# Column order of the TensorE matmuls: moving operand and PSUM output walked in alternating 32-column runs

A Trainium2 kernel in raw Bass, reviewed for correctness before it was run.

## The reference

~~~python
import math
import jax, jax.numpy as jnp
from jax import lax
import numpy as np
D_MODEL = 2048
BATCH = 1
SEQ = 512
DEPTH = 1
A_HEADS = 8
A_HEAD_DIM = 64
A_V_DIM = 2 * A_HEAD_DIM
A_WIDTH = A_HEADS * A_V_DIM
B_HEADS = 8
B_Q_LORA = 512
B_KV_LORA = 512
B_NOPE = 128
B_ROPE = 64
B_V_DIM = 128
B_WIDTH = B_HEADS * B_V_DIM
N_BRANCH = 2
ROPE_THETA = 10000.0
NORM_EPS = 1e-6
SUBLN_EPS = 1e-5
Q_BLOCK = 128
A_Q_COLS = A_HEADS * 2 * A_HEAD_DIM
A_K_COLS = A_HEADS * 2 * A_HEAD_DIM
A_V_COLS = A_WIDTH
A_G_COLS = A_WIDTH
B_CQ_COLS = B_Q_LORA
B_CKV_COLS = B_KV_LORA
B_KR_COLS = B_ROPE
B_G_COLS = B_WIDTH
MERGE_COLS = N_BRANCH * D_MODEL
_SIZES = [A_Q_COLS, A_K_COLS, A_V_COLS, A_G_COLS, B_CQ_COLS, B_CKV_COLS, B_KR_COLS, B_G_COLS, MERGE_COLS]
IN_COLS = sum(_SIZES)
SPLIT_POINTS = [int(v) for v in np.cumsum(_SIZES)[:-1]]
kernel_name = "hybrid_diffattn_mla_gated_encoder"
def _rmsnorm(x, g, eps=NORM_EPS):
    xf = x.astype(jnp.float32)
    y = xf * lax.rsqrt(jnp.mean(xf * xf, axis=-1, keepdims=True) + eps)
    return y.astype(x.dtype) * g
def _lambda_init(layer_idx):
    return 0.8 - 0.6 * math.exp(-0.3 * layer_idx)
def _alibi_slopes(n_heads):
    return jnp.asarray([2.0 ** (-8.0 * (h + 1) / n_heads) for h in range(n_heads)], dtype=jnp.float32)
def _rope_cos_sin(pos):
    half = B_ROPE // 2
    inv = ROPE_THETA ** (-jnp.arange(half, dtype=jnp.float32) / half)
    ang = pos.astype(jnp.float32)[..., None] * inv
    return jnp.cos(ang), jnp.sin(ang)
def _apply_rope(t, cos, sin):
    half = t.shape[-1] // 2
    t1 = t[..., :half].astype(jnp.float32)
    t2 = t[..., half:].astype(jnp.float32)
    out = jnp.concatenate([t1 * cos - t2 * sin, t1 * sin + t2 * cos], axis=-1)
    return out.astype(t.dtype)
def _to_blocks(t):
    b, s = t.shape[0], t.shape[1]
    nb = s // Q_BLOCK
    return t.reshape(b, nb, Q_BLOCK, *t.shape[2:]).swapaxes(0, 1)
def _from_blocks(t):
    nb, b = t.shape[0], t.shape[1]
    return t.swapaxes(0, 1).reshape(b, nb * Q_BLOCK, *t.shape[3:])
def _diff_attention(q1, q2, k1, k2, v, pos_f, lam, slopes):
    scale = A_HEAD_DIM ** -0.5
    def one_block(args):
        qb1, qb2, pb = args
        dist = jnp.abs(pb[:, :, None] - pos_f[:, None, :])
        bias = -slopes[None, :, None, None] * dist[:, None]
        s1 = jnp.einsum('bqhd,bkhd->bhqk', qb1, k1).astype(jnp.float32) * scale + bias
        s2 = jnp.einsum('bqhd,bkhd->bhqk', qb2, k2).astype(jnp.float32) * scale + bias
        p = jax.nn.softmax(s1, axis=-1) - lam * jax.nn.softmax(s2, axis=-1)
        return jnp.einsum('bhqk,bkhe->bqhe', p.astype(v.dtype), v)
    out = lax.map(one_block, (_to_blocks(q1), _to_blocks(q2), _to_blocks(pos_f)))
    return _from_blocks(out)
def _mla_attention(q_nope, q_rope, k_nope, k_rope, v):
    scale = (B_NOPE + B_ROPE) ** -0.5
    def one_block(args):
        qn, qr = args
        s = (jnp.einsum('bqhd,bkhd->bhqk', qn, k_nope)
             + jnp.einsum('bqhr,bkr->bhqk', qr, k_rope)).astype(jnp.float32) * scale
        p = jax.nn.softmax(s, axis=-1)
        return jnp.einsum('bhqk,bkhe->bqhe', p.astype(v.dtype), v)
    out = lax.map(one_block, (_to_blocks(q_nope), _to_blocks(q_rope)))
    return _from_blocks(out)
def setup_inputs(seed: int = 0) -> dict:
    key = jax.random.key(seed)
    ks = jax.random.split(key, 20)
    f32 = jnp.float32
    nrm = lambda k, shape, fan_in: jax.random.normal(k, shape, f32) * (fan_in ** -0.5)
    gain = lambda k, shape: 1.0 + 0.02 * jax.random.normal(k, shape, f32)
    x = jax.random.normal(ks[0], (BATCH, SEQ, D_MODEL), f32)
    offsets = jax.random.randint(ks[1], (BATCH, 1), 0, 1024, dtype=jnp.int32)
    positions = (jnp.arange(SEQ, dtype=jnp.int32)[None, :] + offsets).astype(jnp.int32)
    return {
        "x": x,
        "positions": positions,
        "norm_g": gain(ks[2], (DEPTH, D_MODEL)),
        "w_in": nrm(ks[3], (DEPTH, D_MODEL, IN_COLS), D_MODEL),
        "lam_q1": 0.1 * jax.random.normal(ks[4], (DEPTH, A_HEAD_DIM), f32),
        "lam_k1": 0.1 * jax.random.normal(ks[5], (DEPTH, A_HEAD_DIM), f32),
        "lam_q2": 0.1 * jax.random.normal(ks[6], (DEPTH, A_HEAD_DIM), f32),
        "lam_k2": 0.1 * jax.random.normal(ks[7], (DEPTH, A_HEAD_DIM), f32),
        "a_subln_g": gain(ks[8], (DEPTH, A_V_DIM)),
        "w_oa": nrm(ks[9], (DEPTH, A_WIDTH, D_MODEL), A_WIDTH),
        "q_norm_g": gain(ks[10], (DEPTH, B_Q_LORA)),
        "w_uq": nrm(ks[11], (DEPTH, B_Q_LORA, B_HEADS * (B_NOPE + B_ROPE)), B_Q_LORA),
        "kv_norm_g": gain(ks[12], (DEPTH, B_KV_LORA)),
        "w_ukv": nrm(ks[13], (DEPTH, B_KV_LORA, B_HEADS * (B_NOPE + B_V_DIM)), B_KV_LORA),
        "w_ob": nrm(ks[14], (DEPTH, B_WIDTH, D_MODEL), B_WIDTH),
        "w_out": nrm(ks[15], (DEPTH, D_MODEL, D_MODEL), D_MODEL),
        "final_g": gain(ks[16], (D_MODEL,)),
    }
def reference(x, positions, norm_g, w_in, lam_q1, lam_k1, lam_q2, lam_k2, a_subln_g, w_oa,
              q_norm_g, w_uq, kv_norm_g, w_ukv, w_ob, w_out, final_g):
    b, s, _ = x.shape
    pos_f = positions.astype(jnp.float32)
    slopes = _alibi_slopes(A_HEADS)
    cos, sin = _rope_cos_sin(positions)
    for layer in range(DEPTH):
        lam_init = _lambda_init(layer)
        h = _rmsnorm(x, norm_g[layer])
        proj = h @ w_in[layer]
        aq, ak, av, ag, cq, ckv, kr, bg, mg = jnp.split(proj, SPLIT_POINTS, axis=-1)
        aq = aq.reshape(b, s, A_HEADS, 2, A_HEAD_DIM)
        ak = ak.reshape(b, s, A_HEADS, 2, A_HEAD_DIM)
        av = av.reshape(b, s, A_HEADS, A_V_DIM)
        lam = (jnp.exp(jnp.sum(lam_q1[layer].astype(jnp.float32) * lam_k1[layer].astype(jnp.float32)))
               - jnp.exp(jnp.sum(lam_q2[layer].astype(jnp.float32) * lam_k2[layer].astype(jnp.float32)))
               + lam_init)
        oa = _diff_attention(aq[..., 0, :], aq[..., 1, :], ak[..., 0, :], ak[..., 1, :], av,
                             pos_f, lam, slopes)
        oa = _rmsnorm(oa, a_subln_g[layer], SUBLN_EPS) * (1.0 - lam_init)
        ya = (oa.reshape(b, s, A_WIDTH) * jax.nn.silu(ag)) @ w_oa[layer]
        q = (_rmsnorm(cq, q_norm_g[layer]) @ w_uq[layer]).reshape(b, s, B_HEADS, B_NOPE + B_ROPE)
        kv = (_rmsnorm(ckv, kv_norm_g[layer]) @ w_ukv[layer]).reshape(b, s, B_HEADS, B_NOPE + B_V_DIM)
        q_nope, q_rope = q[..., :B_NOPE], q[..., B_NOPE:]
        k_nope, vb = kv[..., :B_NOPE], kv[..., B_NOPE:]
        q_rope = _apply_rope(q_rope, cos[:, :, None, :], sin[:, :, None, :])
        k_rope = _apply_rope(kr, cos, sin)
        ob = _mla_attention(q_nope, q_rope, k_nope, k_rope, vb)
        yb = (ob.reshape(b, s, B_WIDTH) * jax.nn.silu(bg)) @ w_ob[layer]
        ga, gb = jnp.split(mg, 2, axis=-1)
        merged = jax.nn.sigmoid(ga) * ya + jax.nn.sigmoid(gb) * yb
        x = x + merged @ w_out[layer]
    return _rmsnorm(x, final_g)
_drawn_inputs = setup_inputs
def setup_inputs(seed=0):
    import zlib
    import numpy as np
    out = dict(_drawn_inputs(seed))
    spreads = {}
    factors = {'norm_g': 5.261,
     'lam_k1': 6.959,
     'lam_q2': 7.335,
     'lam_k2': 2.81,
     'a_subln_g': 8.0,
     'q_norm_g': 8.0,
     'kv_norm_g': 8.0,
     'final_g': 2.904}
    for name, (base, spread) in spreads.items():
        noise = np.random.default_rng([zlib.crc32(name.encode()), seed]).standard_normal(out[name].shape)
        drawn = base * np.exp(spread * noise) if base else spread * noise
        out[name] = __import__('jax').numpy.asarray(drawn.astype(out[name].dtype))
    for name, factor in factors.items():
        out[name] = (out[name] * factor).astype(out[name].dtype)
    return out
~~~

## The kernel before

This version passed the check below.

Parts that the change does not touch are left out, as marked.

~~~python
import math
from collections import namedtuple
from contextlib import ExitStack
import concourse.bass as bass
from concourse import mybir
F32 = mybir.dt.float32
F32R = mybir.dt.float32r
I32 = mybir.dt.int32
ALU = mybir.AluOpType
ACT = mybir.ActivationFunctionType
AX_X = mybir.AxisListType.X
P = 128
SEQ, D_MODEL = 512, 2048
TOK = SEQ // P
KT = D_MODEL // P
HEADS = 8
A_DIM, B_NOPE, B_ROPE = 64, 128, 64
LORA = 512
LT = LORA // P
AQ, AK, AV, AG = 0, 1024, 2048, 3072
CQ, CKV, KR, BG, MG = 4096, 4608, 5120, 5184, 6208
A_SCALE = A_DIM ** -0.5
B_SCALE = (B_NOPE + B_ROPE) ** -0.5
LAM_INIT = 0.8 - 0.6 * math.exp(-0.3 * 0)
SLOPE0, SLOPE_RATIO = 2.0 ** (-8.0 / HEADS), 2.0 ** (-8.0 / HEADS)
NORM_EPS, SUBLN_EPS = 1e-6, 1e-5
SLOTS = 4
AHEAD = 2
A_STEPS, C_STEPS, B_STEPS = 6, 8, 4
A_READS = 3
A_READ0 = HEADS * A_READS
C0 = HEADS * A_STEPS
KR_STEP, VB_STEP = 2, 4
C_TURN_AT = (4, 4, 5, 5, 8, 9, 10, 11)
C_TURN_BANK = (2, 3, 4, 5, 2, 3, 2, 3)
VB_COPIES = 2 * 4
B_READS = 3
B_READ0 = A_READ0 + 1
B0 = C0 + C_STEPS
Y0 = B0 + B_STEPS * HEADS - 2
Y_UNITS = [(0, 0), (1, 0), (0, 1), (1, 1), (2, 0), (2, 1), (3, 0), (3, 1)]
U_STEPS = 4
Y_STEPS = U_STEPS * len(Y_UNITS)
Y_END = Y0 + Y_STEPS
TURN_AT = {13: (0, 1), 14: (2, 3), 17: (4, 5), 18: (6, 7), 25: (8, 9), 26: (10, 11)}
TURN_OUT = (12, 13, 14, 15)
GATED_AT = {2: (8, 9), 3: (12,), 4: (10, 11, 13), 5: (14, 15)}
HALF_T, HALF_K = SEQ // 2, KT // 2
M_GROUPS, GROUP = 5, 1024
OUT_G = M_GROUPS
M_RAW, M_HI = 6, 3
OWN_RAW = 4
V_SPLIT = 4
PASSES = [("V0", 0, range(V_SPLIT)), ("V", 0, range(V_SPLIT, HALF_K)), ("V1", 0, range(V_SPLIT))]
PASSES += [(kind, g, range(HALF_K)) for g in range(M_GROUPS) for kind in ("X", "Y")]
L_STEPS = KT // 4
OUT_PASSES = [("C", OUT_G, range(L_STEPS)), ("X", OUT_G, range(HALF_K)), ("Y", OUT_G, range(HALF_K)),
              ("L", OUT_G, range(L_STEPS))]
MID = 512
class MergeStep:
# ... lines 61 to 66 left out
def merge_steps():
    steps, n_sums = [], 0
    for kind, g, ks in PASSES + OUT_PASSES:
        for i in ks:
            n_sums += kind in ("X", "Y")
            steps.append(MergeStep(len(steps), kind, g, i, i == ks[0], i == ks[-1], n_sums))
    n_merge = len(steps) - sum(len(ks) for _, _, ks in OUT_PASSES)
    turn = [0] * M_RAW
    free = [0] * OWN_RAW + [HALF_K + V_SPLIT] * (M_RAW - OWN_RAW)
    for st in steps:
        if st.n == n_merge:
            free = [0] * OWN_RAW + [n_merge + L_STEPS] * (M_RAW - OWN_RAW)
        shared = HALF_K + V_SPLIT <= st.n < n_merge - M_RAW or n_merge + L_STEPS <= st.n < len(steps) - L_STEPS
        slots = range(M_RAW if shared else OWN_RAW)
        if st.n == len(steps) - L_STEPS - 1:
            slots = range(OWN_RAW, M_RAW)
        st.raw = min(slots, key=lambda slot: free[slot])
# ... lines 84 to 90 left out
MERGE, N_MERGE = merge_steps()
OUT0, N_ALL = N_MERGE, len(MERGE)
MID_SPLIT, MID_END = OUT0 + L_STEPS + HALF_K, OUT0 + L_STEPS + 2 * HALF_K
V_STEPS = HALF_K + V_SPLIT
V_HALF = HALF_K - 1
def end_of(kind, g):
    return max(st.n for st in MERGE if st.kind == kind and st.g == g) + 1
FIRST_END = [end_of("X", g) for g in range(M_GROUPS + 1)]
SECOND_END = [end_of("Y", g) for g in range(M_GROUPS + 1)]
SHARED_END = max(st.n for st in MERGE[:N_MERGE] if st.raw >= OWN_RAW) + 1
LATE_AT = (N_MERGE - 3, N_MERGE - 2)
LOW_FIRST = [V_STEPS + i for i in range(4)] + SECOND_END[:M_GROUPS - 1]
LOW_FIRST += [OUT0 + L_STEPS + i for i in range(3)] + [MID_SPLIT]
assert SHARED_END < LATE_AT[0]
UNIT_PAIR = [0, 1, 2, 3, 4, 5, 6, 7, 4, 5, 6, 7, 0, 1, 2, 3]
UNIT_BANK = [2, 3, 4, 5, 6, 7, 4, 5, 6, 7, 4, 5, 6, 7, 4, 5]
EARLY_UNITS = 6
TURN_X_AT = {0: (6,), 1: (7,), 2: (8, 9, 10, 11), 3: (12, 13, 14, 15)}
RAW_AT, SUMS_AT, S12_LO_AT, S34_LO_AT = 4, 5, 6, 7
S12_HI_AT, S34_HI_AT, STORE_A21_AT = 5, 6, 4
C_SQUARE_AT, C_SCALE_AT, C_VAR_AT = (8, 9, 12, 13), (11, 12, 15, 16), (10, 14)
# ... lines 112 to 114 left out
GATED_ORDER = [head for step in sorted(GATED_AT) for head in GATED_AT[step]]
HALVED = (0, 3)
def his_by(n):
    return n + 1 + sum(s <= n for s in HALVED)
WARM_UP, WARM_UP_TURN = 20, 2
ROUND_1 = 1.5 * 2.0 ** 23
ROUND_2048 = 1.5 * 2.0 ** 34
PI_DOWN = 3.1415925
FINAL_STORES = [(1, "last", slice(3 * SEQ, 4 * SEQ)), (2, "start", slice(0, MID))]
X_PARTS = [(0, slice(0, D_MODEL // 2)), (0, slice(D_MODEL // 2, D_MODEL)), (1, slice(0, D_MODEL // 2)),
           (1, slice(D_MODEL // 2, D_MODEL)), (2, slice(0, D_MODEL)), (3, slice(0, D_MODEL))]
X_SPLIT = 2
X_HOME = [2, 3, 0, 1]
HALF_PIECE = SEQ
# ... lines 129 to 145 left out
def hybrid_encoder(nc, x, positions, norm_g, w_in, lam_q1, lam_k1, lam_q2, lam_k2, a_subln_g, w_oa,
                   q_norm_g, w_uq, kv_norm_g, w_ukv, w_ob, w_out, final_g, consts, out):
    ctx = ExitStack()
    with ctx:
        KB = 1024
        base = (nc.sbuf_base + 2 * KB - 1) // (2 * KB) * (2 * KB)
        def at(name, kb, shape, dt=F32):
            return nc.alloc_sbuf_tensor_at(name, shape, dt, offset=base + int(kb * KB))
        def sem(name):
            return ctx.enter_context(nc.semaphore(name))
        h_hi = at("h_hi", 0, [P, KT, SEQ], F32R)
        h_lo = at("h_lo", 32, [P, KT, SEQ], F32R)
        h_raw = at("h_raw", 32, [P, KT, SEQ])
        spare = at("spare", 0, [P, KT, SEQ])
        h_raw1 = at("h_raw1", 144, [P, KT, HALF_T])
        m_raw = at("m_raw", 64, [P, OWN_RAW, 4 * SEQ])
        m_lo = at("m_lo", 64, [P, OWN_RAW, 4 * SEQ], F32R)
# ... lines 163 to 188 left out
        sig = at("sig", 48, [P, 2, TOK, SEQ])
        mg_lo = at("mg_lo", 64, [P, KT, SEQ], F32R)
        mg_hi = at("mg_hi", 128, [P, KT, SEQ], F32R)
        gb_hl = at("gb_hl", 160, [P, HEADS, 2, SEQ], F32R)
        part = at("part", 192, [P, TOK, SEQ])
# ... lines 194 to 271 left out
        duo = [ctx.enter_context(nc.psum_tensor(f"duo{i}", [P, 2 * SEQ], F32)) for i in range(4)]
# ... lines 273 to 279 left out
        c_d = nc.dram_tensor("compressed", (SEQ, 2 * LORA), F32, kind="Internal").ap()
        v_d = nc.dram_tensor("values", (SEQ, HEADS * P), F32, kind="Internal").ap()
        a21_d = nc.dram_tensor("h_part", (P, HALF_K * HALF_T), F32, kind="Internal").ap()
        start_d = nc.dram_tensor("start_columns", (SEQ, MID), F32, kind="Internal").ap()
        sig_d = nc.dram_tensor("gates", (SEQ, 2 * D_MODEL), F32, kind="Internal").ap()
        ACC = bank[0:2]
        SC = bank[2:6]
        TR = bank[6]
        OB = bank[7]
# ... lines 289 to 358 left out
        LOW, HIGH = slice(0, 64), slice(64, P)
        BH = HEADS
        def b_banks(pair):
            return (ACC[1], ACC[0]) if pair[1] == LOW else (ACC[0], ACC[1])
        LAST_PAIR = (HEADS // 2 - 1, HIGH)
# ... lines 364 to 380 left out
        L_BANK = [6, 7, 0, 1]
# ... lines 382 to 389 left out
        def _(sp):
# ... lines 391 to 480 left out
            def gates_in(u):
# ... lines 482 to 485 left out
                sp.dma_start(sig[:, u % 2, :, :], sig_d[:, col:col + SEQ].rearrange("(t p) c -> p t c", p=P)
                             ).then_inc(sig_in[u % 2], 16)
            def residual(dst, cols, done):
                sp.dma_start(dst[:, :, :], x[0, :, cols].rearrange("(t p) c -> p t c", p=P)).then_inc(done, 16)
            def out_loads():
                for n in range(OUT0, N_ALL):
# ... lines 492 to 581 left out
            for t in range(TOK):
                for n, part_name, cols in FINAL_STORES:
                    sp.wait_ge(scaled_v, t * 2 + n)
                    part_of = {"last": last_x, "start": start}[part_name]
                    sp.dma_start(out[0, t * P:(t + 1) * P, cols], part_of[:, t, :]).then_inc(stored, 16)
            sp.wait_ge(stored, 16 * TOK * (len(FINAL_STORES) + 1))
        @block.gpsimd
        def _(pool):
# ... lines 590 to 592 left out
            pool.memset(eps_t, SUBLN_EPS).then_inc(ones_set, 1)
            pool.memset(ones_sq[:, :].bitcast(F32), 1.0).then_inc(ones_set, 1)
            pool.wait_ge(ones_set, 5)
            def rsqrt(dst, src, ready, n, done):
                pool.wait_ge(ready, n)
                pool.tensor_tensor(dst, src, mhalf[:, 0:src.shape[1]], ALU.pow).then_inc(done, 1)
            for t in range(TOK):
                rsqrt(x_rstd[:, t:t + 1], x_var[:, t:t + 1], x_var_ready, t + 1, x_rstd_ready)
# ... lines 601 to 603 left out
            pool.wait_ge(c11_ready, M_GROUPS)
            pool.memset(ka_lo[HIGH, 0, :].bitcast(F32), 0.0).then_inc(zeros_set, 1)
            pool.wait_ge(zeros_set, 1)
            pool.memset(ka_lo[LOW, 1, :].bitcast(F32), 0.0).then_inc(zeros_set, 1)
            pool.wait_ge(zeros_set, 2)
            def halve(h, t):
# ... lines 610 to 622 left out
        def _(act):
# ... lines 624 to 746 left out
            def s34_hi_of(j, place=h_place):
                act.wait_ge(s3_ready, 2 * place.turn + j + 1)
                act.wait_ge(s4_ready, 2 * place.turn + j + 1)
                if place.turn:
                    act.wait_ge(m_turned, KT)
                ks = slice(4 * j, 4 * j + 4)
                act.activation(place.s34_hi[:, ks, :, :], place.s34_raw[:, ks, :, :], ACT.Copy).then_inc(s34_hi_ready, 1)
# ... lines 754 to 799 left out
            def keep_start(t):
# ... lines 801 to 808 left out
                act.dma_start(start_d[t * P:(t + 1) * P, :], o_keep[:, t % 2, :]).then_inc(start_out[t % 2], 16)
            def block_out(buf, g, low, right, done):
                cols = group_cols(g, right) if g else slice(right * SEQ, (right + 1) * SEQ)
                act.dma_start((sig_d if g else v_d)[low * HALF_T:(low + 1) * HALF_T, cols].rearrange(
                    "(j p) c -> p j c", p=P), buf[:, :].rearrange("p (j c) -> p j c", j=2)).then_inc(done, 16)
            def gate11(g):
                act.wait_ge(a_full, 2 * g + 2)
# ... lines 816 to 902 left out
            def squares(h):
# ... lines 904 to 907 left out
                act.wait_ge(o_squared, h)
                act.activation(vT_hi[:, :], vT[:, :], ACT.Copy).then_inc(o_square_hi, 1)
            def logarithm(h):
                act.wait_ge(o_summed, h)
                act.activation(vT[:, :], TR[:, :], ACT.Ln, bias=eps_t, scale=1.0 / P).then_inc(o_log_ready, 1)
            def root(h):
                act.wait_ge(o_log_ready, h)
                act.activation(vT[:, :], vT[:, :], ACT.Exp, scale=-0.5).then_inc(o_rstd_ready, 1)
            def a_step(s, head, cur, prev):
# ... lines 917 to 925 left out
                if s == 2 and cur:
                    act.wait_ge(used, h * A_STEPS + 2)
                    if prev:
                        act.wait_ge(scored, tile_no(h, 0) - 1)
                    for m, rows64 in enumerate((LOW, HIGH)):
                        last = act.activation(qa[rows64, m, :], own[rows64, :], ACT.Copy)
# ... lines 932 to 936 left out
                if s == 4 and cur:
                    act.wait_ge(used, h * A_STEPS + 4)
                    if prev:
                        act.wait_ge(scored, tile_no(h, 0) - 1)
                    for m, rows64 in enumerate((LOW, HIGH)):
                        for half in (LOW, HIGH):
# ... lines 943 to 980 left out
            def rope_his(i):
                act.wait_ge(rope_done, i + 1)
                if i == 0:
                    act.activation(kr_hi[:, :], rope_in[:, :], ACT.Copy).then_inc(rope_hi, 1)
            for s in range(C_STEPS):
                if s == VB_STEP:
# ... lines 987 to 990 left out
                for q in (2 * s, 2 * s + 1):
# ... lines 992 to 1000 left out
                    if q == 2 * VB_STEP:
                        act.wait_ge(used, C0 + KR_STEP + 2)
                        act.activation(rope_sw[LOW, :], ACC[1][HIGH, :], ACT.Copy).then_inc(kr_moved, 1)
                    if q == 2 * VB_STEP + 2:
                        act.wait_ge(kr_summed, 1)
# ... lines 1006 to 1010 left out
            def b_step(s, h, pair, cur, prev):
                H = h + BH
# ... lines 1013 to 1025 left out
                if s == 1 and cur:
# ... lines 1027 to 1031 left out
                    act.wait_ge(used, h * B_STEPS + (B0 + 2))
                    act.wait_ge(scored, tile_no(H, 0) - 1)
                    act.activation(k_hl[:, 0, :], b_banks(pair)[1][:, :], ACT.Copy).then_inc(proj_hi, 1)
                if s == 2 and cur:
                    act.wait_ge(rope_done, pair[0] + 2)
                    if prev:
                        act.wait_ge(scored, tile_no(H, 0) - 1)
                    act.activation(qr_hl[pair[1], :], rope_in[pair[1], :], ACT.Copy).then_inc(rope_hi, 1)
                if s == 3 and cur:
                    exp_b(H, 0, False)
# ... lines 1042 to 1078 left out
            for s in range(Y_STEPS):
# ... lines 1080 to 1091 left out
                if s == 2:
                    act.wait_ge(scored, tile_no(2 * HEADS - 1, 3))
                    act.wait_ge(acc_read, B_READS * (HEADS - 1) + B_READ0 + 1)
                if s == 3:
# ... lines 1096 to 1146 left out
        def _(dve):
# ... lines 1148 to 1165 left out
            def max_a(head, t, first):
                n = tile_no(head, t)
                dve.wait_ge(scored, n)
                if not first:
                    dve.wait_ge(dist_halved, n - TOK)
# ... lines 1171 to 1196 left out
            def max_b(head, t):
                n = tile_no(head, t)
                dve.wait_ge(scored, n)
                dve.reduce_max(mx[:, t:t + 1], SC[t][:, :], AX_X).then_inc(max_taken, 1)
                dve.wait_ge(max_taken, n)
# ... lines 1202 to 1235 left out
            def norm_tile(t):
# ... lines 1237 to 1250 left out
                else:
                    norm_x(t, slice(0, D_MODEL // 2))
                    norm_x(t, slice(D_MODEL // 2, D_MODEL))
            def part_lo(st, p0, p1, done):
                dve.tensor_tensor(lo_of(st, p0, p1), raw_of(st, p0, p1), hi_of(st, p0, p1).bitcast(F32),
                                  ALU.subtract).then_inc(done, 1)
            def merge_lo(n):
                st = MERGE[n]
# ... lines 1259 to 1294 left out
            def whole_of(j, place=h_place):
# ... lines 1296 to 1300 left out
                else:
                    dve.wait_ge(h_lo_ready, len(UNIT_PAIR))
                ks = slice(4 * j, 4 * j + 4)
                low = slice(HALF_K + 4 * j, HALF_K + 4 * j + 4)
# ... lines 1305 to 1310 left out
            def sums_of(j, place=h_place):
# ... lines 1312 to 1314 left out
                done = 2 * place.turn + j + 1
                dve.wait_ge(h_raw_ready, 4 * done)
                dve.tensor_tensor(s1, a21, a22, ALU.add).then_inc(s1_ready, 1)
                dve.wait_ge(s1_ready, done)
                dve.tensor_tensor(s2, s1, a11, ALU.subtract).then_inc(s2_ready, 1)
                dve.wait_ge(s2_ready, done)
                dve.tensor_tensor(a12, a12, s2, ALU.subtract).then_inc(s4_ready, 1)
                dve.tensor_tensor(a11, a11, a21, ALU.subtract).then_inc(s3_ready, 1)
# ... lines 1323 to 1579 left out
            for s in range(C_STEPS):
# ... lines 1581 to 1595 left out
                if s == 4:
                    dve.wait_ge(kr_moved, 1)
                    dve.tensor_tensor(kr_sum[LOW, :], ACC[1][LOW, :], rope_sw[LOW, :], ALU.add).then_inc(acc_read, 1)
                    dve.wait_ge(acc_read, A_READ0 + 1)
                    dve.tensor_copy(kr_sum[HIGH, :], kr_sum[LOW, :]).then_inc(kr_summed, 1)
                if s == 5:
                    rotate(0, kr_sum, kr_turned)
# ... lines 1603 to 1608 left out
            def b_step(s, h, pair, cur, prev):
                H = h + BH
# ... lines 1611 to 1645 left out
            def b_head(h, pair, prev):
                for s in range(B_STEPS):
                    half = s + AHEAD == B_STEPS + 1 or s + AHEAD == B_STEPS and pair[1] == LOW
                    if s == 1 and not prev:
                        proj_split_lo(q_hl, b_banks(pair)[0], BH * 2 + 1)
                    if s or prev:
                        split_lo(Piece(B0 + s + AHEAD, h, B_STEPS), HALF_PIECE if half else 2 * HALF_PIECE)
                    b_step(s, h, pair, True, prev)
                    if not s and not prev:
                        split_lo(Piece(B0 + s + AHEAD, h, B_STEPS), HALF_PIECE if half else 2 * HALF_PIECE)
            b_head(0, (0, LOW), False)
            with dve.Fori(0, HEADS // 2 - 1) as i:
                b_head(i * 2 + 1, (i, HIGH), True)
                b_head(i * 2 + 2, (i + 1, LOW), True)
            last = HEADS - 1
            def quarter_lo(i):
# ... lines 1662 to 1726 left out
            for n in range(OUT0, MID_END):
# ... lines 1728 to 1731 left out
                if n == OUT0:
                    read_unit(len(Y_UNITS) - 1)
                if n < MID_END - 1 and n not in LOW_FIRST:
                    merge_lo(n + 1)
# ... lines 1736 to 1768 left out
                part_of = mid[:, t:t + 2, c * SEQ:(c + 1) * SEQ]
                dve.tensor_tensor(part_of, part_of, block_of_c[:, :, :], ALU.add).then_inc(x_added, 1)
            dve.wait_ge(fg_in, 16)
            for t in range(TOK):
                dve.wait_ge(f_squared, t + 1)
                dve.tensor_tensor(start[:, t, :], start[:, t, :], fg[:, 0:MID], ALU.mult).then_inc(gained, 1)
            for t in range(TOK):
                dve.wait_ge(f_squared, TOK + t + 1)
                dve.tensor_tensor(mid[:, t, :], mid[:, t, :], fg[:, MID:3 * SEQ], ALU.mult).then_inc(gained, 1)
            dve.tensor_tensor(f_sum[:, :], f_ss[:, 0:TOK], f_ss[:, TOK:2 * TOK], ALU.add).then_inc(f_sum_ready, 1)
            dve.wait_ge(f_sum_ready, 1)
            dve.tensor_scalar(f_sum[:, :], f_sum[:, :], 1.0 / D_MODEL, NORM_EPS, ALU.mult, ALU.add).then_inc(f_sum_ready, 1)
            dve.wait_ge(f_sum_ready, 2)
            def add_x(t):
                dve.wait_ge(chunk_done, (TOK - 1) + t + 1)
                dve.wait_ge(last_in, 16)
                dve.tensor_tensor(last_x[:, t, :], bank[L_BANK[t]][:, :], last_x[:, t, :], ALU.add).then_inc(x_added, 1)
            def variance(t):
                dve.wait_ge(f_squared, 2 * TOK + t + 1)
                dve.scalar_tensor_tensor(f_var[:, t:t + 1], f_ss[:, 2 * TOK + t:2 * TOK + t + 1], 1.0 / D_MODEL,
                                         f_sum[:, t:t + 1], ALU.mult, ALU.add).then_inc(f_var_ready, 1)
            def scale_v(t):
                dve.wait_ge(gained, TOK)
                dve.wait_ge(f_rstd_ready, t + 1)
                dve.scalar_tensor_tensor(last_x[:, t, :], last_x[:, t, :], f_rstd[:, t:t + 1], fg[:, 3 * SEQ:D_MODEL],
                                         ALU.mult, ALU.mult).then_inc(scaled_v, 1)
                dve.tensor_scalar(start[:, t, :], start[:, t, :], f_rstd[:, t:t + 1], None, ALU.mult).then_inc(scaled_v, 1)
            for t in range(TOK):
                add_x(t)
                variance(t)
                scale_v(t)
        @block.tensor
        def _(pe):
            def three(dst, lhs_hi, lhs_lo, rhs_hi, rhs_lo, start, stop, onto=False):
                pe.matmul(dst, lhs_hi, rhs_hi, start=start, stop=False, skip_group_check=onto)
                pe.matmul(dst, lhs_hi, rhs_lo, start=False, stop=False, skip_group_check=onto)
                return pe.matmul(dst, lhs_lo, rhs_hi, start=False, stop=stop, skip_group_check=onto)
            def tile(piece, c0, width=P):
                return w_hi[:, piece.slot, c0:c0 + width], w_lo[:, piece.slot, c0:c0 + width]
            def project(piece, dst, half, halves, rhs_hi, rhs_lo, k0, midway=None):
                pe.wait_ge(lo_ready, piece.after(0))
                for k in range(8):
                    if k == 4 and midway:
                        midway()
                    hi, lo = tile(piece, k * P)
                    last = three(dst[:, :], hi, lo, rhs_hi[:, k0 + k, :], rhs_lo[:, k0 + k, :],
                                 half == 0 and k == 0, half == halves - 1 and k == 7)
                last.then_inc(used, 1)
            def scores_a(head, t, first):
                if t == 0:
                    pe.wait_ge(acc_read, head * A_READS + 2)
                if not first or t >= 2:
                    pe.wait_ge(max_taken, tile_no(head, t) - 2)
                a, b = SC[2 * (t % 2)], SC[2 * (t % 2) + 1]
                q = slice(t * P, (t + 1) * P)
                for m, dst in enumerate((a, b)):
                    pe.matmul(dst[:, :], qa[:, m, q], ka[:, m, :], start=True, stop=False)
                for m, dst in enumerate((a, b)):
                    last = pe.matmul(dst[:, :], qa[:, m, q], ka_lo[:, m, :], start=False, stop=True)
                last.then_inc(scored, 1)
            def scores_b(h, t, prev):
                H = h + BH
                if t == 0:
                    pe.wait_ge(acc_read, h * B_READS + (B_READ0 + 3))
                    pe.wait_ge(rope_lo, h + 2)
                if prev:
                    pe.wait_ge(pt_lo_ready, tile_no(H, t) - TOK)
                elif t == 0:
                    pe.wait_ge(v_kept, TOK + VB_COPIES)
                q = slice(t * P, (t + 1) * P)
                dst = SC[t][:, :]
                pe.matmul(dst, q_hl[:, 0, q], k_hl[:, 0, :], start=True, stop=False)
                pe.matmul(dst, q_hl[:, 0, q], k_hl[:, 1, :], start=False, stop=False)
                pe.matmul(dst, q_hl[:, 1, q], k_hl[:, 0, :], start=False, stop=False)
                pe.matmul(dst, qr_hl[:, q], kr_hi[:, :], start=False, stop=False)
                pe.matmul(dst, qr_hl[:, q], kr_lo[:, :], start=False, stop=True).then_inc(scored, 1)
            def turn(src, dst, done):
                for k in range(TOK):
                    last = pe.transpose(dst[:, k * P:(k + 1) * P], src[:, k * P:(k + 1) * P], ident)
                last.then_inc(done, 1)
            def turn_p_a(head, t):
                pe.wait_ge(p_ready, tile_no(head, t))
                if t:
                    pe.wait_ge(pt_lo_ready, tile_no(head, t) - 1)
                elif not isinstance(head, int) or head > 0:
                    pe.wait_ge(o_normed, head)
                turn(e[:, t % 2, 0, :], TR, p_turned)
            def turn_p_b(head, t):
                pe.wait_ge(p_ready, tile_no(head, t))
                turn(e_b[:, t % 2, :], SC[t], p_turned)
            def pv(head, pair, in_a=False):
                if in_a and pair == 0 and (not isinstance(head, int) or head > 0):
                    pe.wait_ge(o_copied, head)
                pe.wait_ge(pt_lo_ready, tile_no(head, 2 * pair + 1))
                pe.wait_ge(v_lo_ready, head + 1)
                for k in range(TOK):
                    last = three(OB[:, pair * 2 * P:(pair + 1) * 2 * P], v_hl[:, 0, k, :], v_hl[:, 1, k, :],
                                 pt[:, 0, k, :], pt[:, 1, k, :], k == 0, k == TOK - 1)
                last.then_inc(pv_done, 1)
            def feature_sums(done):
                pe.matmul(TR[:, :], ones_sq[:, :], vT_hi[:, :], start=True, stop=False)
                pe.matmul(TR[:, :], ones_sq[:, :], vT_lo[:, :], start=False, stop=True).then_inc(done, 1)
            pe.wait_ge(cst_in, 16)
            pe.wait_ge(ones_set, 5)
            def turn_unit(i, t):
                for j in range(2):
                    k = 2 * UNIT_PAIR[i] + j
                    c = j * HALF_T + (t % 2) * P
                    last = pe.transpose(bank[UNIT_BANK[i]][:, c:c + P], x_tok_in[:, X_HOME[t], k * P:(k + 1) * P], ident)
                return last
            def turn_whole(i):
                pe.wait_ge(h_lo_ready, i - 3)
                if i == 8:
                    pe.wait_ge(x_normed, TOK + 1)
                half = 2 * (i >= 8)
                turn_unit(i, half)
                turn_unit(i, half + 1).then_inc(x_turned, 1)
            for _ in range(WARM_UP):
                pe.matmul(bank[0][:, 0:P], ident, ident, start=True, stop=True)
            pe.wait_ge(x_normed, 1)
            for i in range(EARLY_UNITS):
                turn_unit(i, 0)
            for _ in range(WARM_UP_TURN):
                pe.matmul(bank[0][:, 0:P], ident, ident, start=True, stop=True)
            for i in range(EARLY_UNITS):
                pe.wait_ge(x_normed, 2 if i < HALF_K // 2 else 3)
                turn_unit(i, 1).then_inc(x_turned, 1)
            def block_of(place, which, k, j):
                if which in ("S1", "S2", "S3", "S4"):
                    i = int(which[1]) - 1
                    c = slice(j * P, (j + 1) * P)
                    high, low = ((place.s12_hi, place.s12_lo), (place.s34_hi, place.s34_lo))[i // 2]
                    return high[:, k, i % 2, c], low[:, k, i % 2, c]
                k0, t0 = {"A11": (0, 0), "A12": (HALF_K, 0), "A22": (HALF_K, HALF_T)}[which]
                c = slice(t0 + j * P, t0 + (j + 1) * P)
                return place.hi[:, k0 + k, c], place.lo[:, k0 + k, c]
            def product(st, duo_no, which, part_no, onto=False):
                place = place_of(st.g)
                dst = place.duos["ABCD".index(duo_no)]
                w_high, w_low = hi_of(st, part_no, part_no + 1), lo_of(st, part_no, part_no + 1)
                for j in range(2):
                    hi, lo = block_of(place, which, st.k, j)
                    last = three(dst[:, j * SEQ:(j + 1) * SEQ], hi, lo, w_high, w_low,
                                 st.first and not onto, st.final, onto)
                return last
            def start_columns(st):
                if st.k < KT // 4 - 1:
                    pe.wait_ge(mg_lo_ready, 4 * st.k + 4)
                else:
                    pe.wait_ge(mg_lo_ready, KT)
                for t in range(TOK):
                    if st.first:
                        pe.wait_ge(y_read, TOK * 6 + t + 1)
                    q = slice(t * P, (t + 1) * P)
                    for j in range(4):
                        kt = 4 * st.k + j
                        last = three(bank[t][:, :], mg_hi[:, kt, q], mg_lo[:, kt, q], hi_of(st, j, j + 1),
                                     lo_of(st, j, j + 1), kt == 0, kt == KT - 1)
                    if st.final and t < TOK - 1:
                        last.then_inc(chunk_done, 1)
                return last
            def values(st, half):
                i = st.k
                if half == 0:
                    pe.wait_ge(h_lo_ready, i + 1)
                    first_k, last_k = 0, KT - 1
                else:
                    if st.n == V_SPLIT:
                        pe.wait_ge(h_lo_ready, len(UNIT_PAIR))
                    first_k, last_k = 2 * V_SPLIT, 2 * V_SPLIT - 1
                for j in range(2):
# ... lines 1940 to 1944 left out
                    for t in (2 * half, 2 * half + 1):
# ... lines 1946 to 1948 left out
                        for c in range(2):
                            if st.n == 0 and j == 0 and t == 0:
                                pe.wait_ge(m_lo_first, c + 1)
                            w_high, w_low = hi_of(st, 2 * j + c, 2 * j + c + 1), lo_of(st, 2 * j + c, 2 * j + c + 1)
                            last = three(bank[2 * t + c][:, :], h_hi[:, k, q], h_lo[:, k, q], w_high, w_low,
                                         k == first_k, k == last_k)
                return last
# ... lines 1956 to 2080 left out
            def a_head(head, prev):
                h = head.h
                for s in range(A_STEPS):
# ... lines 2084 to 2089 left out
                    if s == 4 and not prev:
                        pe.wait_ge(c12_ready, M_GROUPS)
                        pe.wait_ge(c21_ready, M_GROUPS)
                        pe.wait_ge(c22_ready, M_GROUPS)
                        pe.wait_ge(zeros_set, 2)
                    dst = ACC[head.own if g != 1 else 1 - head.own]
                    project(head.piece(s), dst, s % 2, 2, h_hi, h_lo, 8 * (s % 2),
                            lambda: a_extras(2 * s, h, True, prev))
                    a_extras(2 * s + 1, h, True, prev)
            a_head(Head(0, 0), False)
            a_head(Head(1, A_STEPS), True)
            with pe.Fori(0, HEADS // 2 - 1) as i:
                for head in pair_of_heads(i):
                    a_head(head, True)
            def turn_c(i):
                j, k = i // LT, i % LT
                pe.wait_ge(c_in[j], 16)
                if i < LT:
                    pe.wait_ge(max_taken, HEADS * TOK)
                else:
                    pe.wait_ge(c_lo_ready, i - 1)
                for t in range(TOK):
                    last = pe.transpose(bank[C_TURN_BANK[i]][:, t * P:(t + 1) * P], c_tok[:, j, t, k * P:(k + 1) * P], ident)
                last.then_inc(c_turned, 1)
            def rotary_keys(s):
                piece = Piece(C0 + s)
                pe.wait_ge(lo_ready, piece.after(0))
                for k in range(8):
                    if k == 4:
                        tail(2 * s)
                    kt = 8 * (s % 2) + k
                    both = w_hi[:, piece.slot, k * P:(k + 1) * P]
                    high = w_hi[:, piece.slot, k * P:k * P + B_ROPE]
                    if kt == 0:
                        pe.matmul(ACC[1][:, :], both, h_hi[:, kt, :], start=True, stop=False)
                    last = pe.matmul(ACC[1][LOW, :], high, h_lo[:, kt, :], start=False, stop=False)
                    if kt:
                        last = pe.matmul(ACC[1][:, :], both, h_hi[:, kt, :], start=False, stop=kt == KT - 1)
                last.then_inc(used, 1)
            def tail(q):
                if q < 2 * A_STEPS:
                    a_extras(q, HEADS, False, True)
                for i in range(2 * LT):
                    if C_TURN_AT[i] == q:
                        turn_c(i)
            def token_values(g):
                pieces = [Piece(C0 + VB_STEP + 2 * g + half) for half in range(2)]
                for t in range(TOK):
                    j = g * TOK + t
                    if j == 0:
                        pe.wait_ge(c_lo_ready, LT)
                        pe.wait_ge(max_taken, HEADS * TOK)
                    if j >= 2:
                        pe.wait_ge(v_kept, TOK + j - 1)
                    q = slice(t * P, (t + 1) * P)
                    for kt in range(LT):
                        if t == 0 and kt % 2 == 0:
                            pe.wait_ge(lo_ready, pieces[kt // 2].after(0))
                        hi, lo = tile(pieces[kt // 2], kt % 2 * SEQ, SEQ)
                        last = three(SC[2 + j % 2][:, :], c_hi[:, kt, q], c_lo[:, kt, q], hi, lo, kt == 0, kt == LT - 1)
                        if t == TOK - 1 and kt % 2:
                            last.then_inc(used, 1)
                    if t < TOK - 1:
                        last.then_inc(v_full, 1)
                    tail(2 * VB_STEP + j)
            for s in range(VB_STEP):
                if s == 0:
                    pe.wait_ge(acc_read, A_READ0 - 1)
                if s == KR_STEP:
                    pe.wait_ge(acc_read, A_READ0)
                if s < KR_STEP:
                    project(Piece(C0 + s), ACC[s // 2], s % 2, 2, h_hi, h_lo, 8 * (s % 2), lambda: tail(2 * s))
                else:
                    rotary_keys(s)
# ... lines 2164 to 2172 left out
            def b_extras(s, h, pair, cur, prev):
                H = h + BH
# ... lines 2175 to 2189 left out
            def b_up(h, pair, prev):
# ... lines 2191 to 2193 left out
                if not prev:
                    pe.wait_ge(c_lo_ready, 2 * LT)
                    pe.wait_ge(o_normed, HEADS)
                if pair[1] == LOW:
                    if prev:
                        pe.wait_ge(rope_cos, pair[0])
                    up(piece, P, TR, 1).then_inc(rope_up, 1)
                pe.wait_ge(acc_read, g - 1)
                up(piece, 0, b_banks(pair)[0], 1, 2 * P if pair[1] == LOW else P).then_inc(used, 1)
                b_extras(0, h, pair, True, prev)
                piece = Piece(B0 + 1, h, B_STEPS)
# ... lines 2205 to 2208 left out
            def b_gate(h, pair, prev):
                for s in range(2):
                    if s == 0:
                        pe.wait_ge(acc_read, h * B_READS + (B_READ0 + 2))
                    project(Piece(B0 + 2 + s, h, B_STEPS), b_banks(pair)[0], s, 2, h_hi, h_lo, 8 * s)
                    b_extras(2 + s, h, pair, True, prev)
            b_up(0, (0, LOW), False)
            b_gate(0, (0, LOW), False)
            with pe.Fori(0, HEADS // 2 - 1) as i:
                b_up(i * 2 + 1, (i, HIGH), True)
                b_gate(i * 2 + 1, (i, HIGH), True)
                b_up(i * 2 + 2, (i + 1, LOW), True)
                b_gate(i * 2 + 2, (i + 1, LOW), True)
            last_h = HEADS - 1
            b_up(last_h, LAST_PAIR, True)
# ... lines 2224 to 2297 left out
_INS = ['x', 'positions', 'norm_g', 'w_in', 'lam_q1', 'lam_k1', 'lam_q2', 'lam_k2', 'a_subln_g', 'w_oa',
        'q_norm_g', 'w_uq', 'kv_norm_g', 'w_ukv', 'w_ob', 'w_out', 'final_g']
def kernel(**inputs):
# ... lines 2301 to 2312 left out
    for name, a in [(n, inputs[n]) for n in _INS] + [("consts", consts)]:
        a = _np.ascontiguousarray(a)
        arrays[f"in_{name}_dram"] = a
        args.append(nc.dram_tensor(f"in_{name}_dram", a.shape, _mybir.dt.from_np(a.dtype), kind="ExternalInput").ap())
    args.append(nc.dram_tensor("out_0_dram", (1, SEQ, D_MODEL), _mybir.dt.float32, kind="ExternalOutput").ap())
# ... lines 2318 to 2321 left out
~~~

## The change

Every real product on TensorE now goes through one helper, `multiply`, which views the output and the moving operand through `by_turns`. Instead of streaming columns left to right, a matmul takes `RUN = 32` columns from the first half, then 32 from the second half, and so on. Output and moving operand are permuted identically, so each product lands at the address it had before. Stationary operands, start/stop flags, semaphores and buffers stay as they were.

~~~diff
--- before.py
+++ after.py
@@ -23,8 +23,9 @@
 B_SCALE = (B_NOPE + B_ROPE) ** -0.5
 LAM_INIT = 0.8 - 0.6 * math.exp(-0.3 * 0)
 SLOPE0, SLOPE_RATIO = 2.0 ** (-8.0 / HEADS), 2.0 ** (-8.0 / HEADS)
 NORM_EPS, SUBLN_EPS = 1e-6, 1e-5
+RUN = 32
 SLOTS = 4
 AHEAD = 2
 A_STEPS, C_STEPS, B_STEPS = 6, 8, 4
 A_READS = 3
@@ -1798,12 +1799,20 @@
                 variance(t)
                 scale_v(t)
         @block.tensor
         def _(pe):
+            def by_turns(columns):
+                if len(columns.shape) == 3:
+                    return columns.rearrange("p j (c r) -> p c j r", r=RUN)
+                return columns.rearrange("p (j c r) -> p c j r", j=2, r=RUN)
+            def multiply(dst, lhs, rhs, start, stop, onto=False):
+                return pe.matmul(
+                    by_turns(dst), lhs, by_turns(rhs), start=start, stop=stop, skip_group_check=onto
+                )
             def three(dst, lhs_hi, lhs_lo, rhs_hi, rhs_lo, start, stop, onto=False):
-                pe.matmul(dst, lhs_hi, rhs_hi, start=start, stop=False, skip_group_check=onto)
-                pe.matmul(dst, lhs_hi, rhs_lo, start=False, stop=False, skip_group_check=onto)
-                return pe.matmul(dst, lhs_lo, rhs_hi, start=False, stop=stop, skip_group_check=onto)
+                multiply(dst, lhs_hi, rhs_hi, start=start, stop=False, onto=onto)
+                multiply(dst, lhs_hi, rhs_lo, start=False, stop=False, onto=onto)
+                return multiply(dst, lhs_lo, rhs_hi, start=False, stop=stop, onto=onto)
             def tile(piece, c0, width=P):
                 return w_hi[:, piece.slot, c0:c0 + width], w_lo[:, piece.slot, c0:c0 + width]
             def project(piece, dst, half, halves, rhs_hi, rhs_lo, k0, midway=None):
                 pe.wait_ge(lo_ready, piece.after(0))
@@ -1821,11 +1830,11 @@
                     pe.wait_ge(max_taken, tile_no(head, t) - 2)
                 a, b = SC[2 * (t % 2)], SC[2 * (t % 2) + 1]
                 q = slice(t * P, (t + 1) * P)
                 for m, dst in enumerate((a, b)):
-                    pe.matmul(dst[:, :], qa[:, m, q], ka[:, m, :], start=True, stop=False)
+                    multiply(dst[:, :], qa[:, m, q], ka[:, m, :], start=True, stop=False)
                 for m, dst in enumerate((a, b)):
-                    last = pe.matmul(dst[:, :], qa[:, m, q], ka_lo[:, m, :], start=False, stop=True)
+                    last = multiply(dst[:, :], qa[:, m, q], ka_lo[:, m, :], start=False, stop=True)
                 last.then_inc(scored, 1)
             def scores_b(h, t, prev):
                 H = h + BH
                 if t == 0:
@@ -1836,13 +1845,13 @@
                 elif t == 0:
                     pe.wait_ge(v_kept, TOK + VB_COPIES)
                 q = slice(t * P, (t + 1) * P)
                 dst = SC[t][:, :]
-                pe.matmul(dst, q_hl[:, 0, q], k_hl[:, 0, :], start=True, stop=False)
-                pe.matmul(dst, q_hl[:, 0, q], k_hl[:, 1, :], start=False, stop=False)
-                pe.matmul(dst, q_hl[:, 1, q], k_hl[:, 0, :], start=False, stop=False)
-                pe.matmul(dst, qr_hl[:, q], kr_hi[:, :], start=False, stop=False)
-                pe.matmul(dst, qr_hl[:, q], kr_lo[:, :], start=False, stop=True).then_inc(scored, 1)
+                multiply(dst, q_hl[:, 0, q], k_hl[:, 0, :], start=True, stop=False)
+                multiply(dst, q_hl[:, 0, q], k_hl[:, 1, :], start=False, stop=False)
+                multiply(dst, q_hl[:, 1, q], k_hl[:, 0, :], start=False, stop=False)
+                multiply(dst, qr_hl[:, q], kr_hi[:, :], start=False, stop=False)
+                multiply(dst, qr_hl[:, q], kr_lo[:, :], start=False, stop=True).then_inc(scored, 1)
             def turn(src, dst, done):
                 for k in range(TOK):
                     last = pe.transpose(dst[:, k * P:(k + 1) * P], src[:, k * P:(k + 1) * P], ident)
                 last.then_inc(done, 1)
@@ -1865,10 +1874,10 @@
                     last = three(OB[:, pair * 2 * P:(pair + 1) * 2 * P], v_hl[:, 0, k, :], v_hl[:, 1, k, :],
                                  pt[:, 0, k, :], pt[:, 1, k, :], k == 0, k == TOK - 1)
                 last.then_inc(pv_done, 1)
             def feature_sums(done):
-                pe.matmul(TR[:, :], ones_sq[:, :], vT_hi[:, :], start=True, stop=False)
-                pe.matmul(TR[:, :], ones_sq[:, :], vT_lo[:, :], start=False, stop=True).then_inc(done, 1)
+                multiply(TR[:, :], ones_sq[:, :], vT_hi[:, :], start=True, stop=False)
+                multiply(TR[:, :], ones_sq[:, :], vT_lo[:, :], start=False, stop=True).then_inc(done, 1)
             pe.wait_ge(cst_in, 16)
             pe.wait_ge(ones_set, 5)
             def turn_unit(i, t):
                 for j in range(2):
@@ -2120,12 +2129,12 @@
                     kt = 8 * (s % 2) + k
                     both = w_hi[:, piece.slot, k * P:(k + 1) * P]
                     high = w_hi[:, piece.slot, k * P:k * P + B_ROPE]
                     if kt == 0:
-                        pe.matmul(ACC[1][:, :], both, h_hi[:, kt, :], start=True, stop=False)
-                    last = pe.matmul(ACC[1][LOW, :], high, h_lo[:, kt, :], start=False, stop=False)
+                        multiply(ACC[1][:, :], both, h_hi[:, kt, :], start=True, stop=False)
+                    last = multiply(ACC[1][LOW, :], high, h_lo[:, kt, :], start=False, stop=False)
                     if kt:
-                        last = pe.matmul(ACC[1][:, :], both, h_hi[:, kt, :], start=False, stop=kt == KT - 1)
+                        last = multiply(ACC[1][:, :], both, h_hi[:, kt, :], start=False, stop=kt == KT - 1)
                 last.then_inc(used, 1)
             def tail(q):
                 if q < 2 * A_STEPS:
                     a_extras(q, HEADS, False, True)
~~~

## The check

The check is the build for the chip, then a run in the instruction-level simulator with its race detector on. The run must end, and the outputs must be finite and agree with the reference within bounds. The ways it can end:

A. it passes
B. a data race: two accesses to the same memory (SBUF, PSUM or DRAM) that nothing orders, a PSUM bank conflict among them
C. a semaphore race: a wait that different increments can meet, or an increment or clear that is not ordered with a wait and can change what the wait sees
D. deadlock or hang: instructions wait on each other for ever, whether the build finds the cycle, the simulator stops, or the run times out
E. NaN or inf turns up in an output or on the way
F. wrong values: finite, but they differ from the reference by more than the check allows
G. a read of memory that was never written or still holds another tile's data, or an access out of bounds
H. the build refuses the kernel: no space, an operand or instruction that the hardware rules do not allow, or a check of the builder such as low-precision accumulation
I. the chip stops the program with an error

## The review, before the run

The change stays inside the TensorE block. No wait, increment, buffer or address range moves, so the risk lies in the shape and legality of the new access patterns.

**The permutation.** For a 512-column operand, `"p (j c r) -> p c j r"` with `j=2, r=32` gives counts c=8, j=2, r=32 and steps 32, 256, 1. It visits offsets 0..31, 256..287, 32..63 and so on up to 480..511, each column once. For the 256-column `pv` output it gives c=4, j=2, r=32 and steps 32, 128, 1. `by_turns(dst)` and `by_turns(rhs)` use the same order, so stream element n of the moving operand is still written to its own column. `lhs` is passed through unpermuted, as it must be.

**The three-dimensional branch.** `"p j (c r) -> p c j r"` takes j from the operand, while the flat branch fixes j=2. The two agree only if a three-dimensional operand has a middle size of 2, or if both sides are three-dimensional with equal sizes. One operand to check is `pt[:, 0, k, :]`, against `OB[:, pair * 2 * P:(pair + 1) * 2 * P]`. If it is `[P, 2, 128]` it becomes `[P, 4, 2, 32]`, and the flat 256-column output becomes the same. If it is flat with 256 columns, the result is also the same. A middle size of 4 against a flat output would break; nothing visible has that.

**Divisibility.** The flat form needs a multiple of 64 columns. `project`, `scores_a`, `scores_b`, `feature_sums`, `rotary_keys`, `token_values`, `product`, `values` and `start_columns` stream 512, and `pv` streams 256. The 128-column warm-up matmuls keep plain `pe.matmul`, as do the transposes.

**Hardware limits.** The pattern is a partition dim plus three free dims, within the 4-D operand layout that the Trainium skill gives on its SBUF page. Dim 0 still steps one partition row. In the output the largest later step is 256 elements, inside one bank row, so there no later dim crosses into another tensor. Output stays within one 2 KiB bank and 512 columns. Innermost runs of 32 fp32 values are contiguous and aligned. The remaining doubt is a builder or ISA restriction on dimension count for float32r matmuls. Three free dims is the place that deserves the least trust.

**PSUM bits.** As the Trainium skill's PSUM page states, a starting matmul clears the whole bank over the quadrants it writes, and later matmuls add column by column where the bit is set. The set of columns is unchanged, so `three` still overwrites once and adds twice. `rotary_keys` opens with `multiply(ACC[1][:, :], both, ...)` on 128 partitions, then adds to `ACC[1][LOW, :]`; both views cover all 512 columns. In `pv` the second pair's start clears bits of the first pair's columns only after that group has stopped, as before.

**Group checks and flags.** `onto` still reaches `skip_group_check` through all three calls. `product` passes `onto` as the last positional argument of `three`, whose signature is unchanged. `multiply` returns the instruction, so `last.then_inc(used, 1)` and `.then_inc(scored, 1)` attach to the same final matmul.

**Ordering and counts.** Each old matmul has one new matmul, in the same program order. Increments of `used`, `scored`, `pv_done`, `v_full` and the `feature_sums` semaphore are the same as before, inside the `pe.Fori` loops and outside them. Each pattern's footprint equals the old one exactly, so cross-engine ordering through `acc_read`, `max_taken`, `v_kept` and `pt_lo_ready` protects what it did before.

**Dynamic addressing.** Visible moving operands use fixed indices or `piece.slot`. Splitting and reordering the free columns does not alter a base offset.

**Numerics.** The contraction over partitions and the order of accumulating matmuls are unchanged, so each output element is the same sum. No new memory is read.

**Cost.** Non-contiguous PSUM walks may be slower on the chip, but that does not affect correctness.

Chances: A 87%, B 1%, C 1%, D 1%, E 0.5%, F 2%, G 0.5%, H 6.5%, I 0.5%.

Forecast: A

## The result

The version passed the check. It also gave the right result on a Trainium2 chip.

## Which parts matter

Each of these was run through the same check:

- the change without its part at lines 1840 to 1844 (from `pe.matmul(dst, q_hl[:, 0, q], k_hl[:, 0, :], start=True, stop=False)`) of the kernel before: passed the check
- the change without its part at lines 2124 to 2127 (from `pe.matmul(ACC[1][:, :], both, h_hi[:, kt, :], start=True, stop=False)`) of the kernel before: passed the check

## Why

The change alters only the order in which each TensorE matmul sent through `multiply` visits its columns. Two things have to hold: the output and the moving operand must be permuted alike, and the longer pattern must be legal.

**Same permutation on both sides.** `multiply` calls `by_turns(dst)` and `by_turns(rhs)`. For 512 columns, `"p (j c r) -> p c j r"` with `j=2, r=RUN` gives c = 512 / 64 = 8, with counts 8, 2, 32 and steps 32, 256, 1. The stream visits 0–31, 256–287, 32–63 and so on to 480–511, each column once.
- Stream position 32 reads moving column 256 and writes output column 256, so each product keeps its address.
- Had only the moving operand been permuted, moving column 256 would have landed in output column 32: finite wrong values.
- Had `lhs` gone through `by_turns` too, its free axis, which becomes the output's partitions, would have been reordered. Neither slip was run.

**Flat output against a possible three-dimensional operand.** In `pv`, `OB[:, pair * 2 * P:(pair + 1) * 2 * P]` has 256 columns, giving 4, 2, 32. A moving operand of shape [P, 2, 128] takes the other branch and also gives 4, 2, 32. One of shape [P, 4, 64] would give 2, 4, 32 and visit columns in another order. The allocation of `pt` is not printed, so which branch serves it is not settled. The passing run shows only that every operand that occurs is consistent.

**Legality.** Dim 0 remains the partition step, followed by three free dims. That fits the four-dimensional operand layout that the Trainium skill states on its SBUF page. In the output the largest later step is 256 elements, inside a 512-column bank row. The build accepted these patterns.

**Accumulation.** The Trainium skill's PSUM page says that a starting matmul clears the `has_written` bits of the bank over the quadrants it writes. Later matmuls then add column by column where the bit is set. The set of columns is unchanged, so order within one matmul does not matter.
- In `rotary_keys`, `multiply(ACC[1][:, :], both, h_hi[:, kt, :], start=True, stop=False)` covers all 512 columns before the add into `ACC[1][LOW, :]`.
- In `pv`, each call issues 4 × 3 = 12 matmuls from start to stop before the next group can open in `OB`.
- A start flag set on a second matmul of a group would have discarded the first product; `multiply` takes the flags from its caller.

**Ordering.** Each old matmul has one new matmul at the same place, covering the same bytes. `multiply` returns the instruction, so `last.then_inc(scored, 1)` and `last.then_inc(used, 1)` stay on the same matmul as before. Without that `return`, `last` would be `None` and the build would stop in Python (not run). Waits such as `pe.wait_ge(max_taken, tile_no(head, t) - 2)` guard the same banks as before.

**The partial runs.** With the five matmuls of `scores_b` left plain the check passed, and likewise with the three of `rotary_keys`. Each run returns every matmul of its accumulation group to the old order. They show that those groups do not depend on the order used elsewhere. They do not show whether both orders may be mixed inside one group. No partial run covers `three`, `scores_a` or `feature_sums`.

## On a chip

The version also gave the right result on a Trainium2 chip, so its values are not left open for that run. Its speed is: the Trainium skill's PSUM page warns that non-contiguous patterns slow matmuls significantly, the runs here are 32 contiguous fp32 values, and no timing is shown.

## The review in hindsight

The forecast was right. The deciding step was "`by_turns(dst)` and `by_turns(rhs)` use the same order, so stream element n of the moving operand is still written to its own column", worked out with counts and steps for both 512 and 256 columns. The footprint argument then closed the races, because no wait, increment or byte range moved.

The largest doubt, a limit on dimension count for float32r matmuls, was reasonable to hold open. The skill's four-dimensional layout already pointed to a pass, and the build confirmed it.

One statement is loose: "`three` still overwrites once and adds twice" holds only when `start` is true. In the calls with `start` false, all three matmuls add where the bit is set. The conclusion is unaffected. The shape of `pt` remains open, and the review treats it as open.

## What to carry to other kernels

When a change reorders the columns of a matmul, write out counts and steps for the output and the moving operand at each width in use, and check that the two orders agree and the stationary operand is untouched. Where a helper accepts both flat and three-dimensional operands, check that the split sizes match across its branches. Then compare footprint, flags, program order, waits and the instruction that carries the increment with the old version, since accumulation and ordering rest on them.
